# A change to a kernel

A Trainium2 kernel in Tile for eight cores. Each change is traced through the code before it is run; then its result is given, and at the end why.

## The inputs

From the reference program:

~~~python
D_MODEL = 1024
BATCH = 1
SEQ = 1024
DEPTH = 1
CHUNK = 64
Q_BLOCK = 128
PLE_DIM = 256
GLA_HEADS = 4
GLA_DK = D_MODEL // 8
GLA_DV = D_MODEL // 4
GLA_LOWRANK = 16
GLA_TAU = 16.0
SB_HEADS = 8
SB_DH = D_MODEL // 8
GLA_QK = GLA_HEADS * GLA_DK
GLA_V = GLA_HEADS * GLA_DV
SB_W = SB_HEADS * SB_DH
EPS = 1e-6
kernel_name = "hybrid_gla_stickbreak_gated_block"
_drawn_inputs = setup_float32
def setup_float32(seed: int = 0) -> dict:
    key = jax.random.key(0)
    ks = jax.random.split(key, 16)
    d_in = _d_in()
    f32 = jnp.float32
    def nrm(k, shape, fan_in):
        return jax.random.normal(k, shape, f32) * (fan_in ** -0.5)
    def gain(k, shape):
        return 1.0 + 0.05 * jax.random.normal(k, shape, f32)
    return {
        "x": jax.random.normal(ks[0], (BATCH, SEQ, D_MODEL), f32),
        "p": jax.random.normal(ks[1], (DEPTH, BATCH, SEQ, PLE_DIM), f32),
        "g_mix": gain(ks[2], (DEPTH, D_MODEL)),
        "w_in": nrm(ks[3], (DEPTH, D_MODEL, d_in), D_MODEL),
        "w_alpha": nrm(ks[4], (DEPTH, GLA_LOWRANK, GLA_QK), GLA_LOWRANK),
        "b_alpha": 0.5 + 0.1 * jax.random.normal(ks[5], (DEPTH, GLA_QK), f32),
        "g_gla_out": gain(ks[6], (DEPTH, GLA_HEADS, GLA_DV)),
        "w_out_gla": nrm(ks[7], (DEPTH, GLA_V, D_MODEL), GLA_V),
        "w_out_sb": nrm(ks[8], (DEPTH, SB_W, D_MODEL), SB_W),
        "w_out": nrm(ks[9], (DEPTH, D_MODEL, D_MODEL), D_MODEL),
        "g_ple": gain(ks[10], (DEPTH, D_MODEL)),
        "w_ple_gate": nrm(ks[11], (DEPTH, D_MODEL, D_MODEL), D_MODEL),
        "w_ple": nrm(ks[12], (DEPTH, PLE_DIM, D_MODEL), PLE_DIM),
        "g_final": gain(ks[13], (D_MODEL,)),
    }
def setup_float32(seed=0):
    import zlib
    import numpy as np
    out = dict(_drawn_inputs(seed))
    spreads = {}
    factors = {'b_alpha': 4.586, 'g_gla_out': 3.976, 'g_ple': 20.903}
    for name, (base, spread) in spreads.items():
        noise = np.random.default_rng([zlib.crc32(name.encode()), seed]).standard_normal(out[name].shape)
        drawn = base * np.exp(spread * noise) if base else spread * noise
        out[name] = __import__('jax').numpy.asarray(drawn.astype(out[name].dtype))
    for name, factor in factors.items():
        out[name] = (out[name] * factor).astype(out[name].dtype)
    return out
def setup_inputs():
    return {k: jnp.asarray(v).astype(jnp.bfloat16) for k, v in setup_float32(0).items()}
~~~

## The kernel

This version passes the check below. Parts that the changes do not touch are left out, as marked.

~~~python
import numpy as np
import concourse.bass as bass
import concourse.tile as tile
from concourse import libnrt, mybir
from concourse.masks import make_identity
from concourse.kernels.custom_comms.mesh import (
    tile_mesh_allgather_device,
    tile_mesh_alltoall_device,
)
BF = mybir.dt.bfloat16
F16 = mybir.dt.float16
F32 = mybir.dt.float32
ACTF = mybir.ActivationFunctionType
ALU = mybir.AluOpType
GROUPS = [list(range(8))]
EPS = 1e-6
OFF_QA, OFF_KA, OFF_VA, OFF_LR, OFF_GA = 0, 512, 1024, 2048, 2064
OFF_QB, OFF_KB, OFF_VB, OFF_GB, OFF_M = 3088, 4112, 5136, 6160, 7184
def input_shard_spec():
    pair = ("core_a", "core_b")
    return {
        "w_alpha": (None, None, pair),
        "b_alpha": (None, pair),
        "g_gla_out": (None, pair, None),
    }
def kernel(tc, ins, outs):
# ... lines 27 to 36 left out
    with ExitStack() as st:
        cp = st.enter_context(tc.sbuf_pool(name="const", bufs=1))
        wp = st.enter_context(tc.sbuf_pool(name="wts", bufs=1))
        big = st.enter_context(tc.sbuf_pool(name="big", bufs=1))
        KB = 1024
        RX, RM, RH, RW, RT = 0, 16 * KB, 48 * KB, 64 * KB, 86 * KB
        RB = 94 * KB
# ... lines 44 to 46 left out
        pz = st.enter_context(tc.psum_pool(name="pz", bufs=4))
        po = st.enter_context(tc.psum_pool(name="po", bufs=1))
        xt = []
        def xload(i):
            t = big.tile([128, 1024], BF, name=f"xt{i}", offset=RX + i * 2 * KB)
            nc.sync.dma_start(out=t[:], in_=x_d[i * 128:(i + 1) * 128, :])
            xt.append(t)
        wnext = [RW]
        def wload(off, n, name):
            t = big.tile([128, 8, n], BF, name=name, offset=wnext[0])
            wnext[0] += 16 * n
            nc.sync.dma_start(out=t[:], in_=w_in[:, :, bass.ds(off, n)])
            return t
        hT = big.tile([128, 8, 1024], BF, name="hT", offset=RH)
        pm = cp.tile([8, 128], BF, name="pm")
        prow = cp.tile([11, 128], BF, name="prow")
# ... lines 63 to 80 left out
        wva = big.tile([128, 8, 272], BF, name="wva", offset=wnext[0])
# ... lines 82 to 84 left out
        wal = wp.tile([16, 128], BF, name="wal")
        nc.sync.dma_start(out=wal[:], in_=ins["w_alpha"][0])
        wka = wload(OFF_KA + head * 128, 128, "wka")
        wqa = wload(OFF_QA + head * 128, 128, "wqa")
        x_own = sp.tile([128, 1024], BF, name="x_own")
        p_own = sp.tile([128, 256], BF, name="p_own")
# ... lines 91 to 93 left out
        flag_t = nc.inline_tensor(np.tile(np.array([[0.0], [1.0]], np.float32), (4, 128)).reshape(8, 128), name="flagtab")
        flag = cp.tile([128, 1], F32, name="flag")
        nc.sync.dma_start(out=flag[:], in_=flag_t[bass.ds(pid, 1), :].rearrange("o p -> p o"))
        wm = big.tile([128, 8, 2048], BF, name="wm", offset=RM)
        nc.sync.dma_start(out=wm[:], in_=w_in[:, :, OFF_M:OFF_M + 2048])
        def wfull(key, name, k=8, off=None, later=None):
            t = wp.tile([128, k, 1024], BF, name=name) if off is None else big.tile([128, k, 1024], BF, name=name, offset=off)
            i = nc.sync.dma_start(out=t[:], in_=ins[key][0].rearrange("(k p) c -> p k c", p=128))
            if later is not None:
                tc.add_manual_dep(i.ins, later.ins.name, mybir.DependencyInfo(mybir.DependencyClass.Sync, mybir.DependencyReason.DATA),
                                  reason="exchange before weights")
            return t
        wpl = wfull("w_ple", "wpl", 2)
        wos = wfull("w_out_sb", "wos")
        gfin = cp.tile([128, 1024], BF, name="gfin")
        nc.sync.dma_start(out=gfin[:], in_=ins["g_final"][:].unsqueeze(0).to_broadcast([128, 1024]))
        ident = cp.tile([128, 128], BF, name="ident")
        make_identity(nc, ident[:])
        ones = cp.tile([128, 128], BF, name="ones")
        nc.gpsimd.memset(ones[:], 1.0)
        mhalf = cp.tile([128, 1], F32, name="mhalf")
        nc.gpsimd.memset(mhalf[:], -0.5)
        nc.scalar.preload_act_table_set("silu_and_others")
        def rows_to_cols(rows, n, name):
            pt = pz.tile([128, 8, 128], BF, name="pt", tag="z")
            nc.tensor.transpose(pt[:, 0, 0:(n + 1) // 2 * 2][:, 0:n], rows[:], ident[0:n, 0:n])
            c = cp.tile([128, n], F32, name=name)
            nc.vector.tensor_copy(out=c[:], in_=pt[:, 0, 0:n])
            return c
        NOSYNC = mybir.DependencyInfo(mybir.DependencyClass.NoSync, mybir.DependencyReason.DATA)
        def after(inst, *prev):
            for q in prev:
                tc.add_manual_dep(inst.ins, q.ins.name, NOSYNC, reason="activation table order")
            return inst
        silu_insts, sp_insts, exp_insts, pre = [], [], [], []
        def act_sp(**kw):
            sp_insts.append(after(nc.scalar.activation(func=ACTF.Softplus, **kw), pre[0]))
        def act_el(**kw):
            i = after(nc.scalar.activation(**kw), pre[1])
            exp_insts.append(i)
            return i
        hTo = sp.tile([128, 8, 128], BF, name="hTo")
        ssx = cp.tile([128, 8], F32, name="ssx")
        rsn = cp.tile([128, 8], F32, name="rsn")
        rsB = sp.tile([128, 1024], F32, name="rsB")
        def tr_tile(i):
            pt = pz.tile([128, 8, 128], BF, name="pt", tag="z")
            for k in range(8):
                nc.tensor.transpose(pt[:, k, :], xt[i][:, k * 128:(k + 1) * 128], ident[:])
            return pt
        def gain_hT(hf):
            for k in range(8):
                h = hT[:, k, hf * 512:(hf + 1) * 512]
                nc.vector.tensor_scalar(out=h, in0=h, scalar1=gm[:, k:k + 1], scalar2=None, op0=ALU.mult)
        def sumsq_tile(i):
            junk = sb.tile([128, 1024], BF, name="junk", bufs=1)
            nc.scalar.activation(out=junk[:], in_=xt[i][:], func=ACTF.Square, accum_out=ssx[:, i:i + 1])
        def rs_diag(hf):
# ... lines 152 to 154 left out
            rhi = cp.tile([128, 4], BF, name=f"rhi{hf}")
            nc.gpsimd.tensor_copy(out=rhi[:], in_=rsn[:, sl])
            rlo = cp.tile([128, 4], BF, name=f"rlo{hf}")
            nc.gpsimd.tensor_tensor(out=rlo[:], in0=rsn[:, sl], in1=rhi[:], op=ALU.subtract)
            dg = sb.tile([128, 2, 4, 128], BF, name="dg", tag="dgh", bufs=1)
# ... lines 160 to 163 left out
        def rs_row(hf, dg, scalar):
            ps = po.tile([128, 512], F32, name="oT")
            for part in range(2):
                nc.tensor.matmul(ps[:], lhsT=ones[:], rhs=dg[:, part].rearrange("p a b -> p (a b)"), start=(part == 0), stop=(part == 1))
            if scalar:
                nc.scalar.copy(out=rsB[:, hf * 512:(hf + 1) * 512], in_=ps[:])
            else:
                nc.vector.tensor_copy(out=rsB[:, hf * 512:(hf + 1) * 512], in_=ps[:])
        def projT(w, col, m, src, lo, n=512, z=False):
            ps = pz.tile([128, 512], F32, name="z", tag="z") if z else pacc.tile([128, 512], F32, name="acc")
            for k in range(8):
                nc.tensor.matmul(ps[:m, :n], lhsT=w[:, k, col:col + m], rhs=src[:, k, lo:lo + n],
                                 start=(k == 0), stop=(k == 7))
            return ps
        xoff = [RX]
        def xtmp(name):
            t = big.tile([128, 512], F32, name=name, offset=xoff[0])
            xoff[0] += 2 * KB
            return t
        def silu_from(ps, rsb, name):
            g = xtmp(name + "_g")
            nc.vector.tensor_tensor(out=g[:], in0=ps, in1=rsb, op=ALU.mult)
            r = sp.tile([128, 512], BF, name=name)
            silu_insts.append(nc.scalar.activation(out=r[:], in_=g[:], func=ACTF.Silu))
            return r
        scale = 128.0 ** -0.5
        sgb, sga = [], []
        qTb = sp.tile([128, 1024], BF, name="qTb")
        kTb = sp.tile([128, 1024], BF, name="kTb")
        def sb_gate(hf, ps):
            sgb.append(silu_from(ps[:], rsB[:, hf * 512:(hf + 1) * 512], f"sgb{hf}"))
        def sb_k(hf, ps):
            sl = slice(hf * 512, (hf + 1) * 512)
            nc.vector.tensor_tensor(out=kTb[:, sl], in0=ps[:], in1=rsB[:, sl], op=ALU.mult)
        def sb_q(hf, ps):
            sl = slice(hf * 512, (hf + 1) * 512)
            nc.vector.scalar_tensor_tensor(out=qTb[:, sl], in0=ps[:], scalar=scale, in1=rsB[:, sl], op0=ALU.mult, op1=ALU.mult)
        ntri = cp.tile([128, 128], F16, name="ntri")
        nc.gpsimd.memset(ntri[:], -1.0)
        nc.gpsimd.affine_select(out=ntri[:], in_=ntri[:], compare_op=ALU.is_gt, fill=0.0, base=0,
                                pattern=[[-1, 128]], channel_multiplier=1)
        nones = cp.tile([128, 128], F16, name="nones")
        nc.gpsimd.memset(nones[:], -1.0)
        m01 = cp.tile([128, 128], F16, name="m01")
        nc.gpsimd.memset(m01[:], 1.0)
        nc.gpsimd.affine_select(out=m01[:], in_=m01[:], compare_op=ALU.is_gt, fill=0.0, base=0,
                                pattern=[[1, 128]], channel_multiplier=-1)
        mpast = cp.tile([128, 4, 128], mybir.dt.int8, name="mpast")
        mfut = cp.tile([128, 4, 128], mybir.dt.int8, name="mfut")
        tm = sb.tile([128, 4, 128], BF, name="tm", tag="q2", bufs=2)
        nc.gpsimd.memset(tm[:], 1.0)
        nc.gpsimd.affine_select(out=tm[:], in_=tm[:], compare_op=ALU.is_ge, fill=0.0, base=0,
                                pattern=[[0, 4], [1, 128]], channel_multiplier=-1)
        nc.gpsimd.memset(tm[0:64, :, 64:128], 0.0)
        nc.gpsimd.tensor_copy(out=mpast[:], in_=tm[:])
        tm2 = sb.tile([128, 4, 128], BF, name="tm2", tag="q2", bufs=2)
        nc.gpsimd.memset(tm2[:], 1.0)
        nc.gpsimd.affine_select(out=tm2[:], in_=tm2[:], compare_op=ALU.is_gt, fill=0.0, base=0,
                                pattern=[[0, 4], [-1, 128]], channel_multiplier=1)
        nc.gpsimd.memset(tm2[64:128, :, 0:64], 0.0)
        nc.gpsimd.tensor_copy(out=mfut[:], in_=tm2[:])
        rmask = cp.tile([128, 8, 64], BF, name="rmask")
        nc.gpsimd.memset(rmask[:], 1.0)
        nc.gpsimd.memset(rmask[:, :, 0:1], 0.0)
        epsb = cp.tile([128, 1], F32, name="epsb")
        nc.gpsimd.memset(epsb[:], EPS)
        warm = big.tile([128, 512], BF, name="warm", offset=RB)
        nc.vector.memset(warm[:], 0.0)
        def warm_up(n):
            ps = po.tile([128, 512], F32, name="oT")
            for _ in range(n):
                nc.tensor.matmul(ps[:], lhsT=warm[:, 0:128], rhs=warm[:], start=True, stop=True)
        hTh = big.tile([128, 8, 512], BF, name="hTh", offset=RT)
        rsBh = sp.tile([128, 512], F32, name="rsBh")
        rsnh = cp.tile([128, 4], F32, name="rsnh")
        st_all = sp.tile([128, 8, 256], BF, name="st_all")
        rso = cp.tile([128, 128], F32, name="rso")
# ... lines 241 to 289 left out
        vb = sp.tile([128, 8, 128], BF, name="vb")
        sendB = sp.tile([128, 8, 128], BF, name="sendB")
        sendA = sp.tile([128, 8, 128], BF, name="sendA")
        va = sp.tile([128, 4, 256], BF, name="va")
        lrN = cp.tile([128, 4, 16], BF, name="lrN")
        nbal = cp.tile([128, 1], F32, name="nbal")
        nc.gpsimd.tensor_scalar(out=nbal[:], in0=bal, scalar1=-1.0, scalar2=None, op0=ALU.mult)
        attn = sp.tile([128, 4, 128], BF, name="attn")
        nc.gpsimd.memset(attn[:], 0.0)
        sm = big.tile([128, 4, 512], BF, name="sm", offset=RW + 8 * KB)
        def acc():
            return pacc.tile([128, 512], F32, name="acc")
        def zt():
            return pz.tile([128, 512], F32, name="z", tag="z")
        def v_proj(b, ps):
            for k in range(8):
                nc.tensor.matmul(ps[:, 0:272], lhsT=hTh[:, k, b * 128:(b + 1) * 128], rhs=wva[:, k, :], start=(k == 0), stop=(k == 7))
            nc.vector.tensor_scalar(out=lrN[:, b, :], in0=ps[:, 256:272], scalar1=rsnh[:, b:b + 1], scalar2=None, op0=ALU.mult)
            nc.vector.tensor_scalar(out=va[:, b, :], in0=ps[:, 0:256], scalar1=rsnh[:, b:b + 1], scalar2=None, op0=ALU.mult)
        def sb_v(b2):
            ps = acc()
            for bb in range(4):
                b = b2 * 4 + bb
                for k in range(8):
                    nc.tensor.matmul(ps[:, bb * 128:(bb + 1) * 128], lhsT=hT[:, k, b * 128:(b + 1) * 128],
                                     rhs=wvb[:, k, :], start=(k == 0 and bb == 0), stop=(k == 7), skip_group_check=True)
            nc.vector.tensor_tensor(out=vb[:, b2 * 4:b2 * 4 + 4, :], in0=ps[:].rearrange("p (a b) -> p a b", b=128),
                                    in1=rsn[:, b2 * 4:b2 * 4 + 4].unsqueeze(2).to_broadcast([128, 4, 128]), op=ALU.mult)
        def block(g, j):
            t0 = max(512 * g, 128 * j)
            return t0, 512 * (g + 1) - t0, t0 - 512 * g, 128 * j >= 512 * g
        Ls, Ms, zs = {}, {}, {}
        moff = {}
        off = RW
        for g, j in [(1, j) for j in range(8)] + [(0, 0), (0, 2)]:
            moff[g, j] = off
            off += 2 * block(g, j)[1]
        moff[0, 1], moff[0, 3] = RX + 2 * KB, RX + 2 * KB + 768
        def sb_z(*blocks):
            for g, j in blocks:
                t0, n, _, _ = block(g, j)
                z = zs[g, j] = zt()
                nc.tensor.matmul(z[:, :n], lhsT=kTb[:, j * 128:(j + 1) * 128], rhs=qTb[:, t0:t0 + n], start=True, stop=True,
                                 skip_group_check=True)
        def sb_L(*blocks):
            for g, j in blocks:
                t0, n, o0, diag = block(g, j)
                L = Ls[g, j] = sp.tile([128, n], F16, name=f"L{g}_{j}")
                act_sp(out=L[:], in_=zs[g, j][:, :n])
                if diag:
                    nc.vector.tensor_tensor(out=L[:, 0:128], in0=L[:, 0:128], in1=m01[:], op=ALU.mult)
        def sb_M(*blocks):
            for g, j in blocks:
                n = block(g, j)[1]
                M = Ms[g, j] = big.tile([128, n], F16, name=f"M{g}_{j}", offset=moff[g, j])
                act_sp(out=M[:], in_=zs[g, j][:, :n], scale=-1.0)
        def sb_LM(*blocks):
            for b in blocks:
                sb_L(b)
                sb_M(b)
        laccs = {}
        loff = [RT]
        def sb_lacc(*blocks):
            for g, j in blocks:
                t0, n, o0, diag = block(g, j)
                a = big.tile([128, n], F16, name=f"la{g}_{j}", offset=loff[0])
                loff[0] += 2 * n
                L = Ls[g, j]
                if (g, j + 1) not in laccs:
                    nc.vector.tensor_copy(out=a[:], in_=L[:])
                else:
                    p = laccs[g, j + 1]
                    m = p.shape[1]
                    nc.vector.tensor_tensor(out=a[:, n - m:n], in0=p[:], in1=L[:, n - m:n], op=ALU.add)
                    if n > m:
                        nc.vector.tensor_copy(out=a[:, 0:n - m], in_=L[:, 0:n - m])
                laccs[g, j] = a
        order = [(0, j) for j in range(3, -1, -1)] + [(1, j) for j in range(7, -1, -1)]
        cs_, betas, ws, oTs = {}, {}, {}, {}
        def sb_cum(g, j):
            n = block(g, j)[1]
            c = cs_[g, j] = zt()
            nc.tensor.matmul(c[:, :n], lhsT=ntri[:], rhs=Ls[g, j][:], start=True, stop=True, skip_group_check=True)
            if (g, j + 1) in laccs:
                p = laccs[g, j + 1]
                m = p.shape[1]
                nc.tensor.matmul(c[:, n - m:n], lhsT=nones[:], rhs=p[:], start=False, stop=True, skip_group_check=True)
        def sb_beta(i):
            g, j = order[i]
            n, diag = block(g, j)[1], block(g, j)[3]
            b = betas[g, j] = big.tile([128, 512], BF, name=f"beta{g}_{j}", offset=RW + 12 * KB + (i % 4) * KB)
            act_el(out=b[:, :n], in_=Ms[g, j][:], func=ACTF.Exp, scale=-1.0)
            if diag:
                nc.gpsimd.affine_select(out=b[:, 0:128], in_=b[:, 0:128], compare_op=ALU.is_gt, fill=0.0, base=0,
                                        pattern=[[1, 128]], channel_multiplier=-1)
        def sb_exp(i):
            g, j = order[i]
            n = block(g, j)[1]
            w = ws[g, j] = sb.tile([128, 512], BF, name="w", tag="w", bufs=4)
            act_el(out=w[:, :n], in_=cs_[g, j][:, :n], func=ACTF.Exp)
        def sb_w(i):
            g, j = order[i]
            n = block(g, j)[1]
            w = ws[g, j]
            nc.vector.tensor_tensor(out=w[:, :n], in0=w[:, :n], in1=betas[g, j][:, :n], op=ALU.mult)
        def sb_pv(i):
            g, j = order[i]
            t0, n, o0, diag = block(g, j)
            if g not in oTs:
                oTs[g] = po.tile([128, 512], F32, name="oT")
            nc.tensor.matmul(oTs[g][:, o0:o0 + n], lhsT=vb[:, j, :], rhs=ws[g, j][:, :n], start=(j == 4 * g + 3), stop=(j == 0),
                             skip_group_check=True)
        def sb_out(g):
            nc.vector.tensor_tensor(out=sendB[:, :, g * 64:64 + g * 64], in0=oTs[g][:].rearrange("p (s t) -> p s t", t=64),
                                    in1=sgb[g][:].rearrange("p (s t) -> p s t", t=64), op=ALU.mult)
        def blocksT(ps, js, w, act, fresh, first=0):
            for i, j in enumerate(js):
                for k in range(8):
                    nc.tensor.matmul(ps[:, (first + i) * 128:(first + i + 1) * 128], lhsT=w(k, j), rhs=act(k),
                                     start=(fresh and i == 0 and k == 0), stop=(k == 7), skip_group_check=True)
        def m_part(q, ps, js):
            blocksT(ps, js, lambda k, j: wm[:, k, (4 * q + j) * 128:(4 * q + j + 1) * 128], lambda k: hTo[:, k, :], js[0] == 0, js[0])
        def m_out(q, ps):
            nc.vector.tensor_tensor(out=sm[:, q, :].rearrange("p (j t) -> p j t", j=4), in0=ps[:].rearrange("p (j t) -> p j t", j=4),
                                    in1=rso[:].unsqueeze(1).to_broadcast([128, 4, 128]), op=ALU.mult)
        def proj_part(ps, w, ks):
            for k in ks:
                nc.tensor.matmul(ps[:], lhsT=w[:, k, :], rhs=hTh[:, k, :], start=(k == 0), stop=(k == 7))
        kd = sp.tile([128, 512], BF, name="kd")
        ki = sp.tile([128, 512], BF, name="ki")
        ke = sp.tile([128, 8, 64], BF, name="ke")
        qd = sp.tile([128, 512], BF, name="qd")
        qi = sp.tile([128, 512], BF, name="qi")
        qD = sp.tile([128, 8, 64], BF, name="qD")
        keT = sp.tile([128, 2, 4, 128], BF, name="keT")
        nc.gpsimd.memset(keT[:], 0.0)
        Sb = sp.tile([128, 9, 256], BF, name="Sb")
        st_mine = sp.tile([128, 256], BF, name="st_mine")
        recvB = big.tile([128, 8, 128], BF, name="recvB", offset=RB)
        recvA = big.tile([128, 8, 128], BF, name="recvA", offset=RB + 2 * KB)
        s8 = sp.tile([128, 256], BF, name="s8")
        pT = sp.tile([128, 2, 128], BF, name="pT")
        ple = big.tile([128, 1024], BF, name="ple", offset=RW + 20 * KB)
        eb = sp.tile([128, 8, 64], F32, name="eb")
        enb = sp.tile([128, 8, 64], F32, name="enb")
        eb2 = eb[:].rearrange("p a b -> p (a b)")
        enb2 = enb[:].rearrange("p a b -> p (a b)")
        ctot = cp.tile([128, 8], F32, name="ctot")
        cinc = cp.tile([128, 9], F32, name="cinc")
        nc.gpsimd.memset(cinc[:, 0:1], 0.0)
        onesf = cp.tile([128, 8], F32, name="onesf")
        nc.gpsimd.memset(onesf[:], 1.0)
        dpre = cp.tile([128, 8], F32, name="dpre")
        with tc.manual_schedule(engines={mybir.EngineType.PE, mybir.EngineType.Activation, mybir.EngineType.DVE}):
            v_proj(0, acc())
            sb_z((0, 3), (0, 2))
            v_proj(1, acc())
            sb_LM((0, 3), (0, 2))
            sb_z((0, 1), (0, 0))
            v_proj(2, acc())
            sb_LM((0, 1), (0, 0))
            v_proj(3, acc())
            sb_z((1, 7), (1, 6))
            ptl = pz.tile([128, 8, 128], BF, name="pt", tag="z")
            for b in range(4):
                nc.tensor.transpose(ptl[0:16, b, :], lrN[:, b, :], ident[:])
            lrT = big.tile([16, 512], BF, name="lrT", offset=RX + 14 * KB)
            nc.vector.tensor_copy(out=lrT[:], in_=ptl[0:16, 0:4, :].rearrange("p a b -> p (a b)"))
            sb_LM((1, 7))
            kps = acc()
            proj_part(kps, wka, range(0, 3))
            ups = acc()
            nc.tensor.matmul(ups[:], lhsT=wal[:], rhs=lrT[:], start=True, stop=True)
            sb_LM((1, 6))
            xoff[0] = RX
            spt = xtmp("spt")
            act_sp(out=spt[:], in_=ups[:], scale=-1.0, bias=nbal[:])
            sb_z((1, 5))
            proj_part(kps, wka, range(3, 6))
            sb_z((1, 4))
            proj_part(kps, wka, range(6, 8))
            cs = big.tile([128, 8, 64], F32, name="cs", offset=RX + 8 * KB)
            cs2 = cs[:].rearrange("p a b -> p (a b)")
            nc.vector.tensor_tensor_scan(out=cs2, data0=rmask[:].rearrange("p a b -> p (a b)"), data1=spt[:],
                                         initial=0.0, op0=ALU.mult, op1=ALU.add)
            nc.vector.tensor_copy(out=ctot[:], in_=cs[:, :, 63])
            nc.vector.tensor_tensor_scan(out=cinc[:, 1:9], data0=onesf[:], data1=ctot[:], initial=0.0,
                                         op0=ALU.mult, op1=ALU.add)
            kn = big.tile([128, 512], F32, name="kn", offset=RX + 10 * KB)
            nc.vector.tensor_tensor(out=kn[:], in0=kps[:], in1=rsBh[:], op=ALU.mult)
            sb_LM((1, 5), (1, 4))
            qps = acc()
            proj_part(qps, wqa, range(0, 3))
            sb_z((1, 3))
            proj_part(qps, wqa, range(3, 7))
            sb_z((1, 2))
            proj_part(qps, wqa, range(7, 8))
            qn = big.tile([128, 512], F32, name="qn", offset=RX + 12 * KB)
            nc.vector.scalar_tensor_tensor(out=qn[:], in0=qps[:], scalar=scale, in1=rsBh[:], op0=ALU.mult, op1=ALU.mult)
            sb_LM((1, 3))
            sb_lacc((0, 3), (0, 2), (0, 1), (1, 7), (1, 6), (1, 5), (1, 4))
            sb_z((1, 1), (1, 0))
            sb_LM((1, 2))
            sb_v(0)
            sb_lacc((1, 3))
            sb_LM((1, 1), (1, 0))
            sb_lacc((1, 2))
            sb_v(1)
            sb_lacc((1, 1))
            pre.append(after(nc.scalar.preload_act_table_set("natural_log_exp_and_others"), *sp_insts))
            act_el(out=enb2, in_=cs2, func=ACTF.Exp, scale=1.0 / 16)
            act_el(out=eb2, in_=cs2, func=ACTF.Exp, scale=-1.0 / 16)
            act_el(out=dpre[:], in_=cinc[:, 0:8], func=ACTF.Exp, scale=-1.0 / 16)
            ps2 = acc()
            m_part(2, ps2, [0, 1, 2, 3])
            for i in range(4):
                sb_cum(*order[i])
            nc.vector.tensor_tensor(out=kd[:], in0=kn[:], in1=enb2, op=ALU.mult)
            nc.vector.tensor_tensor(out=ke[:], in0=kd[:].rearrange("p (a b) -> p a b", b=64),
                                    in1=eb[:, :, 63:64].to_broadcast([128, 8, 64]), op=ALU.mult)
            ke2 = ke[:].rearrange("p a b -> p (a b)")
            ptk = po.tile([128, 4, 128], BF, name="ptk", tag="oT")
            for b in range(4):
                nc.tensor.transpose(ptk[:, b, :], ke2[:, b * 128:(b + 1) * 128], ident[:])
            for cc in range(2):
                nc.vector.tensor_copy(out=keT[cc * 64:(cc + 1) * 64, cc], in_=ptk[cc * 64:(cc + 1) * 64])
            for i in range(2):
                sb_beta(i)
                sb_exp(i)
            sb_w(0)
            sb_w(1)
            m_out(2, ps2)
            kvs = {}
            def state_kv(c2):
                kvs[c2] = acc()
                for cc in range(2):
                    nc.tensor.matmul(kvs[c2][:, cc * 256:(cc + 1) * 256], lhsT=keT[:, cc, c2, :], rhs=va[:, c2, :],
                                     start=True, stop=True, skip_group_check=True)
            Sf = [None]
            def state(n):
                kv = kvs[n // 2][:, (n % 2) * 256:(n % 2) * 256 + 256]
                Sn = sb.tile([128, 256], F32, name="Sn", bufs=4)
                if n == 0:
                    nc.vector.tensor_copy(out=Sn[:], in_=kv)
                else:
                    nc.vector.scalar_tensor_tensor(out=Sn[:], in0=Sf[0][:], scalar=eb[:, n, 63:64], in1=kv, op0=ALU.mult, op1=ALU.add)
                nc.gpsimd.tensor_copy(out=Sb[:, n + 1, :], in_=Sn[:])
                Sf[0] = Sn
            state_kv(0)
            state_kv(1)
            ps3 = None
            for i in range(2, 14):
                if i < 12:
                    sb_beta(i)
                    sb_exp(i)
                if i < 6:
                    state(2 * i - 4)
                    state(2 * i - 3)
                    if i < 4:
                        state_kv(i)
                if i == 5:
                    nc.gpsimd.tensor_copy(out=st_mine[:], in_=Sb[:, 8, :])
                    nc.gpsimd.tensor_tensor(out=ki[:], in0=kn[:], in1=eb2, op=ALU.mult)
                    nc.gpsimd.tensor_tensor(out=qi[:], in0=qn[:], in1=enb2, op=ALU.mult)
                if i + 2 < 12:
                    sb_cum(*order[i + 2])
                if i in (3, 5, 7, 9):
                    if ps3 is None:
                        ps3 = acc()
                    m_part(3, ps3, [(i - 3) // 2])
                sb_pv(i - 2)
                if i - 2 == 3:
                    sb_out(0)
                if i < 12:
                    sb_w(i)
                if i == 6:
                    nc.vector.tensor_tensor(out=qd[:], in0=qn[:], in1=eb2, op=ALU.mult)
                    nc.gpsimd.tensor_tensor(out=qD[:], in0=qd[:].rearrange("p (a b) -> p a b", b=64),
                                            in1=dpre[:].unsqueeze(2).to_broadcast([128, 8, 64]), op=ALU.mult)
                if i in (9, 10):
                    kk, qq, mk = (kd, qd, mpast) if i == 9 else (ki, qi, mfut)
                    pp = acc()
                    for b in range(4):
                        nc.tensor.matmul(pp[:, b * 128:(b + 1) * 128], lhsT=kk[:, b * 128:(b + 1) * 128],
                                         rhs=qq[:, b * 128:(b + 1) * 128], start=True, stop=True, skip_group_check=True)
                    nc.vector.copy_predicated(out=attn[:].rearrange("p a b -> p (a b)"),
                                              mask=mk[:].rearrange("p a b -> p (a b)"), data=pp[:])
            sb_out(1)
        tile_mesh_allgather_device(tc, st_all[:], st_mine[:], "R p f -> S p R f", replica_groups=GROUPS)
        tile_mesh_alltoall_device(tc, recvB[:], sendB[:], replica_groups=GROUPS)
        with tc.manual_schedule(engines={mybir.EngineType.PE, mybir.EngineType.Activation, mybir.EngineType.DVE}):
            m_out(3, ps3)
            os_ = []
            for b in range(2):
                o = acc()
                os_.append(o)
                for blk in range(4):
                    nc.tensor.matmul(o[:, blk * 128:(blk + 1) * 128], lhsT=va[:, blk, b * 128:(b + 1) * 128],
                                     rhs=attn[:, blk, :], start=(blk == 0), stop=False, skip_group_check=True)
                for n in range(1, 8):
                    nc.tensor.matmul(o[:, n * 64:(n + 1) * 64], lhsT=Sb[:, n, b * 128:(b + 1) * 128],
                                     rhs=qd[:, n * 64:(n + 1) * 64], start=False, stop=False, skip_group_check=True)
            s8_inst = nc.vector.tensor_scalar(out=s8[:].unsqueeze(1), in0=st_all[:, bass.ds((vpid // 2) * 2, 1), :], scalar1=flag[:], scalar2=None, op0=ALU.mult)
            ops = []
            sq = []
            for b in range(2):
# ... lines 596 to 598 left out
                q2 = sb.tile([128, 512], BF, name="q2", bufs=2)
                nc.scalar.activation(out=q2[:], in_=o[:], func=ACTF.Square)
                of = sb.tile([128, 512], F32, name="of", tag="t32", bufs=3)
                nc.vector.scalar_tensor_tensor(out=of[:], in0=o[:], scalar=gg[:, b:b + 1], in1=sga[b][:], op0=ALU.mult, op1=ALU.mult)
                ops.append(of)
                sq.append(q2)
            ps0 = zt()
            m_part(0, ps0, [0, 1, 2, 3])
            m_out(0, ps0)
            ssp = acc()
            for b in range(2):
                nc.tensor.matmul(ssp[:], lhsT=ones[:], rhs=sq[b][:], start=(b == 0), stop=(b == 1))
            rsg = sb.tile([128, 512], F32, name="rsg", tag="t32", bufs=3)
            act_el(out=rsg[:], in_=ssp[:], func=ACTF.Ln, scale=1.0 / 256, bias=epsb[:])
            act_el(out=rsg[:], in_=rsg[:], func=ACTF.Exp, scale=-0.5)
            pt = pz.tile([128, 8, 128], BF, name="pt", tag="z")
            for k in range(2):
                nc.tensor.transpose(pt[:, k, :], p_own[:, k * 128:(k + 1) * 128], ident[:])
            nc.vector.tensor_copy(out=pT[:], in_=pt[:, 0:2, :])
            ps1 = zt()
            m_part(1, ps1, [0, 1, 2, 3])
            for b in range(2):
                nc.vector.tensor_tensor(out=sendA[:, :, b * 64:(b + 1) * 64], in0=ops[b][:].rearrange("p (s t) -> p s t", t=64),
                                        in1=rsg[:].rearrange("p (s t) -> p s t", t=64), op=ALU.mult)
            m_out(1, ps1)
            for hf in range(2):
                ps = acc()
                for k in range(2):
                    nc.tensor.matmul(ps[:], lhsT=pT[:, k, :], rhs=wpl[:, k, hf * 512:(hf + 1) * 512], start=(k == 0), stop=(k == 1))
                nc.vector.tensor_copy(out=ple[:, hf * 512:(hf + 1) * 512], in_=ps[:])
        tile_mesh_alltoall_device(tc, recvA[:], sendA[:], replica_groups=GROUPS)
        rA = big.tile([128, 4, 2, 2, 64], BF, name="rA", offset=RT)
        for a in range(2):
            rA_inst = nc.gpsimd.tensor_copy(out=rA[:, :, :, a, :],
                                  in_=recvA[:].rearrange("p (h a) f -> p h a f", a=2)[:, :, a, :].rearrange("p h (b t) -> p h b t", b=2))
        wo = wfull("w_out", "wo", off=RH)
        wog = wfull("w_out_gla", "wog", off=RX, later=s8_inst)
        wpg = wfull("w_ple_gate", "wpg", off=RM, later=rA_inst)
        for q in (2, 3, 0, 1):
            after(nc.scalar.activation(out=sm[:, q, :], in_=sm[:, q, :], func=ACTF.Sigmoid), *exp_insts)
        mgT = big.tile([128, 8, 128], BF, name="mgT", offset=RW + 14 * KB)
        uT = big.tile([128, 8, 128], BF, name="uT", offset=RW + 18 * KB)
        t2s = []
        for hf in range(2):
            pb = pacc.tile([128, 512], F32, name="acc")
            blocksT(pb, range(4), lambda k, j: wos[:, k, (4 * hf + j) * 128:(4 * hf + j + 1) * 128], lambda k: recvB[:, k, :], True)
            t2 = big.tile([128, 512], F32, name=f"t2{hf}", offset=RW + (4 + 2 * hf) * KB)
# ... lines 646 to 648 left out
        def banks():
            return [pz.tile([128, 512], F32, name="z", tag="z") for _ in range(2)]
        def quarter(ps, q):
            return ps[q][:, 0:256] if len(ps) == 4 else ps[q % 2][:, (q // 2) * 256:(q // 2) * 256 + 256]
        def mm(ps, q, ks, lhs, w, fresh):
            for k in ks:
                nc.tensor.matmul(quarter(ps, q), lhsT=lhs(k), rhs=w[:, k, qs[q]],
                                 start=(fresh and k == 0 and q < (4 if len(ps) == 4 else 2)), stop=(k == 7), skip_group_check=True)
        def transpose_q(dst, src, q, gain):
            pt = pacc.tile([128, 2, 128], BF, name="ptq", tag="acc")
            for k in range(2):
                nc.tensor.transpose(pt[:, k, :], src[:, (q * 2 + k) * 128:(q * 2 + k + 1) * 128], ident[:])
            nc.vector.tensor_tensor(out=dst[:, q * 2:q * 2 + 2, :], in0=pt[:],
                                    in1=gain[:, q * 2:q * 2 + 2].unsqueeze(2).to_broadcast([128, 2, 128]), op=ALU.mult)
        def chained(ps, srcT, src, w, gain, fresh, done):
            L = lambda k: srcT[:, k, :]
            for q in range(4):
                mm(ps, q, (0, 1), L, w, fresh)
            if src is not None:
                transpose_q(srcT, src, 2, gain)
            for q in range(4):
# ... lines 670 to 693 left out
        xb = big.tile([128, 1024], BF, name="xb", offset=RW + 16 * KB)
        x2 = big.tile([128, 1024], F32, name="x2", offset=RW + 4 * KB)
        x2g = big.tile([128, 1024], F32, name="x2g", offset=RW)
        yo = big.tile([128, 1024], BF, name="yo", offset=RT + 6 * KB)
        s1 = cp.tile([128, 3], F32, name="s1")
        nc.gpsimd.memset(s1[:, 2:3], EPS)
        s2 = cp.tile([128, 4], F32, name="s2")
        junkv = sb.tile([128, 1024], BF, name="junkv", tag="dgh", bufs=1)
        def sumsq(src, acc):
            junk = sb.tile([128, 1024], BF, name="junk", bufs=1)
            nc.scalar.activation(out=junk[:, 0:256], in_=src, func=ACTF.Square, scale=1.0 / 32, accum_out=acc)
        def rsqrt4(parts, name):
            t = cp.tile([128, 1], F32, name=name)
            nc.vector.tensor_reduce(out=t[:], in_=parts[:], op=ALU.add, axis=mybir.AxisListType.X)
            nc.gpsimd.tensor_tensor(out=t[:], in0=t[:], in1=mhalf[:], op=ALU.pow)
            return t
        def to_x1(q, src):
            nc.tensor.matmul(quarter(x1, q), lhsT=ident[:], rhs=src, start=False, stop=True, skip_group_check=True)
        def x1_done(q):
            nc.vector.tensor_tensor(out=xb[:, qs[q]], in0=quarter(x1, q), in1=x_own[:, qs[q]], op=ALU.add)
            if q == 3:
                for b in range(2):
                    junk = sb.tile([128, 1024], BF, name="junk", bufs=1)
                    nc.scalar.activation(out=junk[:, 0:512], in_=xb[:, b * 512:(b + 1) * 512], func=ACTF.Square, scale=1.0 / 32,
                                         accum_out=s1[:, b:b + 1])
            if q >= 2:
                transpose_q(uT, xb, q - 2, gple)
            if q == 3:
                to_x1(0, x_own[:, qs[0]])
                to_x1(2, x_own[:, qs[2]])
        with tc.manual_schedule(engines={mybir.EngineType.PE}):
            pa = banks()
            for q in range(4):
# ... lines 727 to 729 left out
                t1 = sb.tile([128, 256], F32, name="t1", bufs=2)
# ... lines 731 to 734 left out
            pg = banks() + [po.tile([128, 512], F32, name="oT"), pacc.tile([128, 512], F32, name="acc")]
# ... lines 736 to 738 left out
            def gate_done(q):
                es[q] = big.tile([128, 256], BF, name=f"e{q}", offset=RW + 8 * KB + q * 512)
                gd[q] = big.tile([128, 256], BF, name=f"gd{q}", offset=RW + 10 * KB + q * 512)
                nc.scalar.activation(out=es[q][:], in_=quarter(pg, q), func=ACTF.Sigmoid, scale=rs1[:])
# ... lines 743 to 746 left out
            def gated(q):
                nc.vector.tensor_tensor(out=gd[q][:], in0=es[q][:], in1=ple[:, qs[q]], op=ALU.mult)
            def added(q):
                nc.vector.tensor_tensor(out=x2[:, qs[q]], in0=gd[q][:], in1=quarter(x1, q), op=ALU.add)
            def gained(q, eng):
                eng.tensor_tensor(out=x2g[:, qs[q]], in0=x2[:, qs[q]], in1=gfin[:, qs[q]], op=ALU.mult)
# ... lines 753 to 772 left out
        yall = big.tile([128, 8, 1024], BF, name="yall", offset=RM + 16 * KB)
        o4 = out[0].rearrange("(a r j) d -> a j r d", a=2, j=64)
        NP, RP = 8, 16
# ... lines 776 to 800 left out
~~~

## The check

Each version is built for the chip and then run in the instruction-level simulator with its race detector on. The run must end, and the outputs must be finite and agree with the reference within bounds. A version can fail by a data race, a semaphore race, a deadlock, NaN or inf, wrong values, a read of memory that it has not written, or a refusal by the build. The simulator fills memory that was never written with NaN and refuses most reads of bytes that still belong to an earlier tile. Tile gives a tile its slot at its first write; tiles of one tag take their slots in the order in which the code first writes them, while other ready work may be reordered; a deadlock over slots is found when the kernel is built.

## Change 1, to the kernel above

~~~diff
--- before.py
+++ after.py
@@ -204,10 +204,6 @@
                                 pattern=[[-1, 128]], channel_multiplier=1)
         nones = cp.tile([128, 128], F16, name="nones")
         nc.gpsimd.memset(nones[:], -1.0)
-        m01 = cp.tile([128, 128], F16, name="m01")
-        nc.gpsimd.memset(m01[:], 1.0)
-        nc.gpsimd.affine_select(out=m01[:], in_=m01[:], compare_op=ALU.is_gt, fill=0.0, base=0,
-                                pattern=[[1, 128]], channel_multiplier=-1)
         mpast = cp.tile([128, 4, 128], mybir.dt.int8, name="mpast")
         mfut = cp.tile([128, 4, 128], mybir.dt.int8, name="mfut")
         tm = sb.tile([128, 4, 128], BF, name="tm", tag="q2", bufs=2)
@@ -337,12 +333,16 @@
                 L = Ls[g, j] = sp.tile([128, n], F16, name=f"L{g}_{j}")
                 act_sp(out=L[:], in_=zs[g, j][:, :n])
                 if diag:
-                    nc.vector.tensor_tensor(out=L[:, 0:128], in0=L[:, 0:128], in1=m01[:], op=ALU.mult)
+                    nc.gpsimd.affine_select(out=L[:, 0:128], in_=L[:, 0:128], compare_op=ALU.is_gt, fill=0.0, base=0,
+                                            pattern=[[1, 128]], channel_multiplier=-1)
         def sb_M(*blocks):
             for g, j in blocks:
-                n = block(g, j)[1]
+                n, diag = block(g, j)[1], block(g, j)[3]
                 M = Ms[g, j] = big.tile([128, n], F16, name=f"M{g}_{j}", offset=moff[g, j])
                 act_sp(out=M[:], in_=zs[g, j][:, :n], scale=-1.0)
+                if diag:
+                    nc.gpsimd.affine_select(out=M[:, 0:128], in_=M[:, 0:128], compare_op=ALU.is_gt, fill=60000.0, base=0,
+                                            pattern=[[1, 128]], channel_multiplier=-1)
         def sb_LM(*blocks):
             for b in blocks:
                 sb_L(b)
@@ -376,12 +376,9 @@
                 nc.tensor.matmul(c[:, n - m:n], lhsT=nones[:], rhs=p[:], start=False, stop=True, skip_group_check=True)
         def sb_beta(i):
             g, j = order[i]
-            n, diag = block(g, j)[1], block(g, j)[3]
+            n = block(g, j)[1]
             b = betas[g, j] = big.tile([128, 512], BF, name=f"beta{g}_{j}", offset=RW + 12 * KB + (i % 4) * KB)
             act_el(out=b[:, :n], in_=Ms[g, j][:], func=ACTF.Exp, scale=-1.0)
-            if diag:
-                nc.gpsimd.affine_select(out=b[:, 0:128], in_=b[:, 0:128], compare_op=ALU.is_gt, fill=0.0, base=0,
-                                        pattern=[[1, 128]], channel_multiplier=-1)
         def sb_exp(i):
             g, j = order[i]
             n = block(g, j)[1]
@@ -448,26 +445,34 @@
             sb_z((0, 1), (0, 0))
             v_proj(2, acc())
             sb_LM((0, 1), (0, 0))
+            sb_z((1, 7), (1, 6))
+            sb_lacc((0, 3))
             v_proj(3, acc())
-            sb_z((1, 7), (1, 6))
-            ptl = pz.tile([128, 8, 128], BF, name="pt", tag="z")
+            sb_z((1, 5))
+            sb_LM((1, 7), (1, 6))
+            ptl = po.tile([128, 8, 128], BF, name="ptl", tag="oT")
             for b in range(4):
                 nc.tensor.transpose(ptl[0:16, b, :], lrN[:, b, :], ident[:])
             lrT = big.tile([16, 512], BF, name="lrT", offset=RX + 14 * KB)
             nc.vector.tensor_copy(out=lrT[:], in_=ptl[0:16, 0:4, :].rearrange("p a b -> p (a b)"))
-            sb_LM((1, 7))
+            sb_z((1, 4))
             kps = acc()
-            proj_part(kps, wka, range(0, 3))
+            proj_part(kps, wka, range(0, 2))
+            sb_z((1, 3))
             ups = acc()
             nc.tensor.matmul(ups[:], lhsT=wal[:], rhs=lrT[:], start=True, stop=True)
-            sb_LM((1, 6))
+            sb_lacc((0, 2), (0, 1))
+            sb_LM((1, 5))
+            proj_part(kps, wka, range(2, 4))
+            sb_z((1, 2))
             xoff[0] = RX
             spt = xtmp("spt")
             act_sp(out=spt[:], in_=ups[:], scale=-1.0, bias=nbal[:])
-            sb_z((1, 5))
-            proj_part(kps, wka, range(3, 6))
-            sb_z((1, 4))
+            sb_LM((1, 4))
+            proj_part(kps, wka, range(4, 6))
+            sb_z((1, 1))
             proj_part(kps, wka, range(6, 8))
+            sb_lacc((1, 7), (1, 6), (1, 5))
             cs = big.tile([128, 8, 64], F32, name="cs", offset=RX + 8 * KB)
             cs2 = cs[:].rearrange("p a b -> p (a b)")
             nc.vector.tensor_tensor_scan(out=cs2, data0=rmask[:].rearrange("p a b -> p (a b)"), data1=spt[:],
@@ -477,48 +482,40 @@
                                          op0=ALU.mult, op1=ALU.add)
             kn = big.tile([128, 512], F32, name="kn", offset=RX + 10 * KB)
             nc.vector.tensor_tensor(out=kn[:], in0=kps[:], in1=rsBh[:], op=ALU.mult)
-            sb_LM((1, 5), (1, 4))
+            sb_LM((1, 3))
             qps = acc()
-            proj_part(qps, wqa, range(0, 3))
-            sb_z((1, 3))
-            proj_part(qps, wqa, range(3, 7))
-            sb_z((1, 2))
-            proj_part(qps, wqa, range(7, 8))
+            proj_part(qps, wqa, range(0, 2))
+            sb_z((1, 0))
+            proj_part(qps, wqa, range(2, 8))
+            sb_lacc((1, 4))
+            sb_LM((1, 2))
             qn = big.tile([128, 512], F32, name="qn", offset=RX + 12 * KB)
+            sb_lacc((1, 3))
             nc.vector.scalar_tensor_tensor(out=qn[:], in0=qps[:], scalar=scale, in1=rsBh[:], op0=ALU.mult, op1=ALU.mult)
-            sb_LM((1, 3))
-            sb_lacc((0, 3), (0, 2), (0, 1), (1, 7), (1, 6), (1, 5), (1, 4))
-            sb_z((1, 1), (1, 0))
-            sb_LM((1, 2))
+            sb_LM((1, 1), (1, 0))
+            sb_lacc((1, 2), (1, 1))
             sb_v(0)
-            sb_lacc((1, 3))
-            sb_LM((1, 1), (1, 0))
-            sb_lacc((1, 2))
-            sb_v(1)
-            sb_lacc((1, 1))
             pre.append(after(nc.scalar.preload_act_table_set("natural_log_exp_and_others"), *sp_insts))
             act_el(out=enb2, in_=cs2, func=ACTF.Exp, scale=1.0 / 16)
             act_el(out=eb2, in_=cs2, func=ACTF.Exp, scale=-1.0 / 16)
             act_el(out=dpre[:], in_=cinc[:, 0:8], func=ACTF.Exp, scale=-1.0 / 16)
-            ps2 = acc()
-            m_part(2, ps2, [0, 1, 2, 3])
             for i in range(4):
                 sb_cum(*order[i])
             nc.vector.tensor_tensor(out=kd[:], in0=kn[:], in1=enb2, op=ALU.mult)
             nc.vector.tensor_tensor(out=ke[:], in0=kd[:].rearrange("p (a b) -> p a b", b=64),
                                     in1=eb[:, :, 63:64].to_broadcast([128, 8, 64]), op=ALU.mult)
             ke2 = ke[:].rearrange("p a b -> p (a b)")
+            for i in range(2):
+                sb_beta(i)
+                sb_exp(i)
+            sb_w(0)
+            sb_w(1)
+            sb_v(1)
             ptk = po.tile([128, 4, 128], BF, name="ptk", tag="oT")
             for b in range(4):
                 nc.tensor.transpose(ptk[:, b, :], ke2[:, b * 128:(b + 1) * 128], ident[:])
             for cc in range(2):
                 nc.vector.tensor_copy(out=keT[cc * 64:(cc + 1) * 64, cc], in_=ptk[cc * 64:(cc + 1) * 64])
-            for i in range(2):
-                sb_beta(i)
-                sb_exp(i)
-            sb_w(0)
-            sb_w(1)
-            m_out(2, ps2)
             kvs = {}
             def state_kv(c2):
                 kvs[c2] = acc()
@@ -528,6 +525,9 @@
             Sf = [None]
             def state(n):
                 kv = kvs[n // 2][:, (n % 2) * 256:(n % 2) * 256 + 256]
+                if n == 7:
+                    nc.vector.scalar_tensor_tensor(out=st_mine[:], in0=Sf[0][:], scalar=eb[:, n, 63:64], in1=kv, op0=ALU.mult, op1=ALU.add)
+                    return
                 Sn = sb.tile([128, 256], F32, name="Sn", bufs=4)
                 if n == 0:
                     nc.vector.tensor_copy(out=Sn[:], in_=kv)
@@ -535,39 +535,32 @@
                     nc.vector.scalar_tensor_tensor(out=Sn[:], in0=Sf[0][:], scalar=eb[:, n, 63:64], in1=kv, op0=ALU.mult, op1=ALU.add)
                 nc.gpsimd.tensor_copy(out=Sb[:, n + 1, :], in_=Sn[:])
                 Sf[0] = Sn
-            state_kv(0)
-            state_kv(1)
-            ps3 = None
             for i in range(2, 14):
                 if i < 12:
                     sb_beta(i)
                     sb_exp(i)
-                if i < 6:
-                    state(2 * i - 4)
-                    state(2 * i - 3)
-                    if i < 4:
-                        state_kv(i)
-                if i == 5:
-                    nc.gpsimd.tensor_copy(out=st_mine[:], in_=Sb[:, 8, :])
-                    nc.gpsimd.tensor_tensor(out=ki[:], in0=kn[:], in1=eb2, op=ALU.mult)
-                    nc.gpsimd.tensor_tensor(out=qi[:], in0=qn[:], in1=enb2, op=ALU.mult)
                 if i + 2 < 12:
                     sb_cum(*order[i + 2])
-                if i in (3, 5, 7, 9):
-                    if ps3 is None:
-                        ps3 = acc()
-                    m_part(3, ps3, [(i - 3) // 2])
+                if i in (2, 3, 4, 5):
+                    state_kv(i - 2)
                 sb_pv(i - 2)
+                if i < 12:
+                    sb_w(i)
+                if i in (3, 4, 5, 6):
+                    state(2 * i - 6)
+                    state(2 * i - 5)
                 if i - 2 == 3:
                     sb_out(0)
-                if i < 12:
-                    sb_w(i)
-                if i == 6:
+                if i == 3:
+                    nc.gpsimd.tensor_tensor(out=ki[:], in0=kn[:], in1=eb2, op=ALU.mult)
+                if i == 5:
+                    nc.gpsimd.tensor_tensor(out=qi[:], in0=qn[:], in1=enb2, op=ALU.mult)
+                if i == 7:
                     nc.vector.tensor_tensor(out=qd[:], in0=qn[:], in1=eb2, op=ALU.mult)
                     nc.gpsimd.tensor_tensor(out=qD[:], in0=qd[:].rearrange("p (a b) -> p a b", b=64),
                                             in1=dpre[:].unsqueeze(2).to_broadcast([128, 8, 64]), op=ALU.mult)
-                if i in (9, 10):
-                    kk, qq, mk = (kd, qd, mpast) if i == 9 else (ki, qi, mfut)
+                if i in (10, 11):
+                    kk, qq, mk = (kd, qd, mpast) if i == 10 else (ki, qi, mfut)
                     pp = acc()
                     for b in range(4):
                         nc.tensor.matmul(pp[:, b * 128:(b + 1) * 128], lhsT=kk[:, b * 128:(b + 1) * 128],
@@ -578,7 +571,6 @@
         tile_mesh_allgather_device(tc, st_all[:], st_mine[:], "R p f -> S p R f", replica_groups=GROUPS)
         tile_mesh_alltoall_device(tc, recvB[:], sendB[:], replica_groups=GROUPS)
         with tc.manual_schedule(engines={mybir.EngineType.PE, mybir.EngineType.Activation, mybir.EngineType.DVE}):
-            m_out(3, ps3)
             os_ = []
             for b in range(2):
                 o = acc()
@@ -589,6 +581,10 @@
                 for n in range(1, 8):
                     nc.tensor.matmul(o[:, n * 64:(n + 1) * 64], lhsT=Sb[:, n, b * 128:(b + 1) * 128],
                                      rhs=qd[:, n * 64:(n + 1) * 64], start=False, stop=False, skip_group_check=True)
+            for q in (2, 3):
+                ps = zt()
+                m_part(q, ps, [0, 1, 2, 3])
+                m_out(q, ps)
             s8_inst = nc.vector.tensor_scalar(out=s8[:].unsqueeze(1), in0=st_all[:, bass.ds((vpid // 2) * 2, 1), :], scalar1=flag[:], scalar2=None, op0=ALU.mult)
             ops = []
             sq = []
@@ -631,8 +627,8 @@
         for a in range(2):
             rA_inst = nc.gpsimd.tensor_copy(out=rA[:, :, :, a, :],
                                   in_=recvA[:].rearrange("p (h a) f -> p h a f", a=2)[:, :, a, :].rearrange("p h (b t) -> p h b t", b=2))
-        wo = wfull("w_out", "wo", off=RH)
-        wog = wfull("w_out_gla", "wog", off=RX, later=s8_inst)
+        wog = wfull("w_out_gla", "wog", off=RH)
+        wo = wfull("w_out", "wo", off=RX, later=s8_inst)
         wpg = wfull("w_ple_gate", "wpg", off=RM, later=rA_inst)
         for q in (2, 3, 0, 1):
             after(nc.scalar.activation(out=sm[:, q, :], in_=sm[:, q, :], func=ACTF.Sigmoid), *exp_insts)
~~~

### Trace

1. The hunks in order.
 - a) `m01` and its memset and select are removed (const pool).
 - b) `sb_L` masks diagonal L blocks with a GpSimd `affine_select`. `sb_M` masks diagonal M blocks with fill 60000.0 (F16, SBUF).
 - c) `sb_beta` loses its select.
 - d) The front is reordered. `sb_z((1, 7), (1, 6))` and `sb_lacc((0, 3))` now stand before `v_proj(3, acc())`. `ptl` moves from tag z to pool `po`, tag "oT". The kps, ups and qps parts interleave with z, LM and lacc. Tiles at RW (M) and RT (la) are involved.
 - e) `sb_v(1)` moves after two betas, and `m_part(2)` is gone from here.
 - f) `state(7)` writes `st_mine` on DVE.
 - g) The main loop shifts state, `ki`, `qi`, `qd` and `pp` by about one trip.
 - h) `m_part` and `m_out` for q = 2, 3 move after the collectives, with tag z.
 - i) `wog` goes to RH and `wo` to RX.

2. Masks. The old code multiplied L by 0/1 with condition `[[1, 128]]`, multiplier -1, `is_gt`. The new select uses the same condition with fill 0, so L has the same values. On M, 60000 is below the F16 maximum of 65504. Beta is Exp(-M), so Exp(-60000) is 0, which equals the removed fill on beta. `n, diag = block(g, j)[1], block(g, j)[3]` defines `diag` in `sb_M`. The operands are SBUF tiles, which GpSimd may access. No printed line reads `m01` any more. Values agree.

3. PSUM tags. `pz` has 4 slots. First writes run z(0,3), z(0,2), z(0,1), z(0,0), then (1,7) and (1,6), which take the slots of (0,3) and (0,2). Those two were read by LM earlier in ACT order. Then (1,5) and (1,4) take the slots of (0,1) and (0,0), whose LM also stands earlier. (1,3) needs z(1,7), and `sb_LM((1, 7), (1, 6))` stands before it. (1,0) takes the slot of (1,4), whose LM also precedes it. `ptl` is 8*128*2 = 2048 bytes, one bank. Its tag "oT" has one slot, next used by `ptk`, which is written after the `lrT` copy. No cycle shows here.

4. M over weights at RW. By size, M (1,0) to (1,4) fill RW+0 to 5 KB, then (1,5) 768 B, (1,6) 512 B, (1,7) 256 B, (0,0) 1024 B, (0,2) 512 B, ending at RW+8 KB. M(1,5), M(1,4), M(1,3) and M(1,2) are now written before some kps or qps reads. Do they hit `wka` or `wqa`? These two are loaded after `wva` (4352 bytes). In the passing code M(0,2) and M(0,0), at 6.5 to 8 KB, are written before `v_proj(3)` reads `wva`. The exact offsets lie in left-out loads, so this point is set down as likely harmless and not relied on.

5. The la tiles. `loff = [RT]`, and `sb_lacc` does `a = big.tile([128, n], F16, name=f"la{g}_{j}", offset=loff[0])`. The first call is now `sb_lacc((0, 3))`: block(0,3) has t0 = 384 and n = 128, so la0_3 occupies RT to RT+256 bytes. Who else holds those bytes? `hTh = big.tile([128, 8, 512], BF, name="hTh", offset=RT)` is 8*512*2 = 8192 bytes, RT to RT+8 KB, up to RB. Is hTh finished by then? Its readers still to come are:
 - `v_proj(3)`: `lhsT=hTh[:, k, 384:512]` for k = 0..7;
 - `proj_part(kps, ...)`: `rhs=hTh[:, k, :]` for k = 0..7;
 - `proj_part(qps, ...)`: the same.
 
 In the old order every `sb_lacc` stood after `proj_part(qps, wqa, range(7, 8))`, the last hTh read. In the new order `sb_lacc((0, 3))` stands before `v_proj(3, acc())`, and before all of kps and qps. Neither offset was changed by the diff.

6. Size of the overlap over the next calls. la0_2 (256 columns, 512 B) and la0_1 (384 columns, 768 B) take RT+256 to RT+1536, placed before kps k = 2 to 7. Each hTh k row is 1024 B, so rows k = 0 and half of k = 1 are covered. Then (1,7), (1,6) and (1,5) add 256 + 512 + 768 and reach RT+3072, before qps reads k = 0, 1, 2. Even la0_3 alone covers `hTh[:, 0, 0:128]`, which kps reads at k = 0 in `proj_part(kps, wka, range(0, 2))`.

7. What the machine does with this. la0_3 receives its place at its first write, the DVE `tensor_copy`. That place is free only after hTh is released, and a tile's release depends on all its accessors, here down to the last qps matmul. The block is a `manual_schedule` for PE, Activation and DVE, so DVE keeps the written order. Behind la0_3 on DVE stand the two reads of `v_proj(3)` that produce `lrN[:, 3, :]` and `va[:, 3, :]`. PE needs `lrN[:, 3, :]` for the fourth `ptl` transpose, which stands before kps and qps on PE. Hence: la0_3 waits for hTh's release; the release waits for the kps and qps matmuls; those stand behind the transpose; the transpose waits for lrN; lrN stands behind la0_3. Can another order break this? The engines involved are all under manual schedule, so the cycle holds on every schedule. If placement did not wait, kps k = 0 would instead read bytes now owned by la0_3, a read of another tile's data.

8. Remaining places, briefly. `sb_v(1)` after betas 0 and 1 (RW+12 to 14 KB) depends on where `wvb` lies; that load is left out. `state(7)` reads `Sf[0]` from state 6, and the printed Sb reads are n = 1..7, so the missing Sb[:, 8] has no printed reader. `st_mine` is written at trip i = 6, before the allgather. The last hT read in the block is `sb_v(1)`, well before `wog` lands at RH. `wo` at RX still has `later=s8_inst`, behind the printed uses of kn and qn. `pp` at i = 10 and 11 follows `qd` at i = 7. Nothing here is met before step 7.

9. Weighing. The early `sb_lacc((0, 3))` claims hTh's bytes while hTh has reads to come, and the DVE, PE and release cycle closes on itself. The forecast is a slot deadlock, found when the kernel is built. The next likely form is a read of bytes belonging to another tile.

Verdict before the run: it deadlocks (chance of passing: 4 in 100).

### Result

The version deadlocked.

~~~text
concourse.bass_interp.DeadlockException: Deadlock detected!
Tile la0_3_557 (needed by I-558, InstTensorCopy from kernel.py::359) is waiting for a slot of tag 'offset=88064 bytes=256 bufs=1 align_bytes=32' of pool 'big' (bufs=1); live tiles on the bytes of that tag's free slots: hTh_221.
Tile wog_1148 (needed by I-1149, InstDMACopy from kernel.py::101) is waiting for a slot of tag 'offset=49152 bytes=16384 bufs=1 align_bytes=32' of pool 'big' (bufs=1); all of that tag's slots are held by hT_122.
If the tiles on a line above must be live at the same time, raise bufs= for their tag or give some of them another tag.
If tiles on the same bytes must be live at the same time, give one of them other bytes, for example with offset= or a larger ring window.
Core 0, ins I-568, InstTensorScalarPtr from kernel.py::303 deadlocked waiting for instruction I-558, InstTensorCopy from kernel.py::359 to start in instruction I-568
Core 0, ins I-569, InstTensorScalarPtr from kernel.py::304 deadlocked waiting for instruction I-568, InstTensorScalarPtr from kernel.py::303 to start in instruction I-569
Core 0, ins I-592, InstMatmult from kernel.py::455 deadlocked waiting for instruction I-568, InstTensorScalarPtr from kernel.py::303 to complete in instruction I-592
Core 0, ins I-594, InstTensorCopy from kernel.py::457 deadlocked waiting for instruction I-592, InstMatmult from kernel.py::455 to complete in instruction I-594
Core 0, ins I-594, InstTensorCopy from kernel.py::457 deadlocked waiting for instruction I-569, InstTensorScalarPtr from kernel.py::304 to start in instruction I-594
Core 0, ins I-596, InstMatmult from kernel.py::328 deadlocked waiting for instruction I-592, InstMatmult from kernel.py::455 to start in instruction I-596
Core 0, ins I-598, InstMatmult from kernel.py::414 deadlocked waiting for instruction I-596, InstMatmult from kernel.py::328 to start in instruction I-598
[cut]
~~~

## Trying a fix

Steps 5 to 7 found this: la0_3_557 wants offset 88064, which is RT, while hTh_221 is live, and I-568 to I-592 close the loop. The six early la tiles need 3072 bytes off hTh; RX+4 KB to RX+7 KB has no later printed owner before the weight load.

~~~diff
--- before.py
+++ after.py
@@ -349,5 +349,5 @@
                 sb_M(b)
         laccs = {}
-        loff = [RT]
+        loff = [RX + 4 * KB]
         def sb_lacc(*blocks):
             for g, j in blocks:
@@ -488,4 +488,5 @@
             sb_z((1, 0))
             proj_part(qps, wqa, range(2, 8))
+            loff[0] = RT
             sb_lacc((1, 4))
             sb_LM((1, 2))
~~~

The early la tiles leave hTh alone, and from la1_4 on the remaining 4096 bytes start at RT behind the last qps matmul. The wait of wog for hT should go once `sb_v(1)` runs. The RX bytes likely held x tiles and gate temporaries, done before the first Softplus. A left-out owner of RX+4 KB to RX+7 KB, or a fault in the later reordering that this deadlock hid, remains the risk. Chance of passing: 84 in 100.

The patched version passed the check.

The run confirms that the cycle is gone and that `wog` gets its place; the patched version was not run on a chip. The patch cures the fault by address alone: the six early tiles keep their places in the written order, and nothing of the change is given up. (1, 4) to (1, 1) stay on the bytes of `hTh`, behind its reads. No run tests the other hunks alone.

## Why change 1 failed

The deciding rule is that a tile placed by offset gets its bytes only when the earlier tile on them is released, and that this release waits for all of the earlier tile's accessors. It comes from Tile's behaviour, and the message bears it out. The wait becomes a deadlock because the written order puts later uses of `hTh` behind the waiting write. I-568 to I-592 alone do not close the loop, as the fix section has it: the printed chain runs on through I-596 to I-598, a matmul of `proj_part` that reads `hTh`, and `hTh` is not released before that read. In the passing kernel the same `loff` lines were safe because every `sb_lacc` followed the last qps part.

On a chip. The build stops while the instructions are being ordered, so no program exists and nothing reaches a chip.

The trace in hindsight. The forecast was right, by the real cause. Step 7 decided it, and steps 5 and 6 recount correctly (256 + 512 + 768 = 1536, then 3072).

Step 1 g) is false for two of its items: `ki` moves from `i == 5` to `i == 3`, two trips earlier, and `qi` stays at `i == 5`; only `state`, `qd` and `pp` move one trip later. Step 1 h) is false for one item: `m_out(3, ps3)` already stood after the collectives. Step 4 is false in one item: it lists "M(1,2)" among the tiles "now written before some kps or qps reads", yet `sb_LM((1, 2))` stands after `proj_part(qps, wqa, range(2, 8))`, the last such read. Step 8's "still" is wrong for `wo`, which had no `later=` before; it is the load at RX that keeps `later=s8_inst`. Step 4's weight offsets and step 8's `sb_v(1)` doubt rested on left-out loads. The failing run settles neither; the patched version keeps those lines and passes, so the check does not fail on them there.

To carry over. When a change moves a first write earlier in a manually scheduled block, and that tile has a fixed `offset=` on another tile's bytes, list every use of the other tile that is still to come and check that none is, or depends on, an instruction queued behind the moved write.
